# A change to a kernel

A Trainium2 kernel in Tile. Each change is traced through the code before it is run; then its result is given, and at the end why.

## The inputs

From the reference program:

~~~python
D_MODEL = 1024
BATCH = 1
SEQ = 1024
DEPTH = 1
DEC_BATCH = 8
DEC_SEQ = 1
PAST_LEN = 256
PAGE_SIZE = 128
N_HEADS = 16
HEAD_DIM = 64
KV_HEADS = 4
Q_PER_KV = N_HEADS // KV_HEADS
ATTN_SCALE = HEAD_DIM ** -0.5
IDX_HEADS = 8
IDX_DIM = 64
IDX_SCALE = IDX_DIM ** -0.5
IDX_W_SCALE = IDX_HEADS ** -0.5
TOPK_MAX = 256
QBLK = 128
D_SGU = D_MODEL
SGU_GROUPS = 8
SGU_CH = D_SGU // SGU_GROUPS
CHUNK = 128
D_FF = 4 * D_MODEL
PLE_DIM = 256
EPS = 1e-6
IN_SPLITS = (N_HEADS * HEAD_DIM, KV_HEADS * HEAD_DIM, KV_HEADS * HEAD_DIM,
             IDX_HEADS * IDX_DIM, IDX_DIM, IDX_HEADS, D_SGU, D_SGU, D_MODEL, D_MODEL)
IN_WIDTH = sum(IN_SPLITS)
kernel_name = "dsa_gmlp_gated_hybrid_step"
_first_inputs = setup_inputs
_narrow_inputs = setup_inputs
~~~

The reference program's inputs, by name, type and shape:

~~~text
x_prompt: float32 [1, 1024, 1024]
x_sample: float32 [8, 1, 1024]
cache_k: float32 [1, 20, 128, 4, 64]
cache_v: float32 [1, 20, 128, 4, 64]
cache_kidx: float32 [1, 20, 128, 64]
page_table: int32 [8, 2]
p_prompt: float32 [1, 1, 1024, 256]
p_sample: float32 [1, 8, 1, 256]
g_mix: float32 [1, 1024]
w_in: float32 [1, 1024, 6216]
g_q: float32 [1, 64]
g_k: float32 [1, 64]
g_sgu: float32 [1, 1024]
w_s: float32 [1, 8, 128, 128]
b_s: float32 [1, 8, 128]
w_o: float32 [1, 1024, 1024]
g_ffn: float32 [1, 1024]
w_up: float32 [1, 1024, 4096]
w_down: float32 [1, 4096, 1024]
g_ple: float32 [1, 1024]
w_pg: float32 [1, 1024, 1024]
w_p: float32 [1, 256, 1024]
~~~

## The kernel

This version passes the check below. Parts that the changes do not touch are left out, as marked.

~~~python
from contextlib import ExitStack
import concourse.bass as bass
import concourse.tile as tile
from concourse import mybir
from concourse._compat import with_exitstack
from concourse.masks import make_identity
F32 = mybir.dt.float32
F32R = mybir.dt.float32r
I32 = mybir.dt.int32
AF = mybir.ActivationFunctionType
ALU = mybir.AluOpType
PSUM = bass.MemoryType.PSUM
DRAM = bass.MemoryType.DRAM
P = 128
D = 1024
S = 1024
NB = 8
T = S + NB
G = T // 3
KC = D // P
NT = S // P
HQ = 16
HKV = 4
HD = 64
HI = 8
PAST = 256
NPG = 2
LD = PAST + 1
TOPK = 256
TOPK_D = 64
FFB = 8
TH = T // 2
TQ = T // 4
DOWN = [FFB - 1] + list(range(FFB - 1))
EPS = 1e-6
NG, FILL = 2, 3.0
LAT, LAT2, SLACK, S_FIRST, T_LAST = 180.0, 60.0, 0.0, 1.5, 0.1
NSLOT = 37
AHEAD = {"q": -800.0, "k": -800.0, "v": -800.0, "ga": -800.0, "vb": -800.0, "u": -1500.0}
GROUP_NS = 3530.0
TAKEN = -3.2e38
FUTURE = -3.0e38
BETWEEN = -3.1e38
HIDE = -1e30
GROUPS = [(0, G), (G, 2 * G), (2 * G, 3 * G)]
LATE = [(TOPK, TOPK + (T - TOPK) // 2), (TOPK + (T - TOPK) // 2, T)]
class Counted:
    def __init__(self, eng, count):
        self._eng, self._count = eng, count
    def __getattr__(self, name):
        fn = getattr(self._eng, name)
        def call(*args, **kw):
            self._count(name, args, kw)
            return fn(*args, **kw)
        return call
@with_exitstack
def step_kernel(ctx, tc, xT, pT, w_in, w_o, w_up, w_down, w_pg, w_p, gv, gqk, wsT, b_s,
                cache_k, cache_v, cache_ki, pages, yT, kT, kiT, v_nat, vn_nat, vnsT):
    nc = tc.nc
    act, pool, sp = nc.scalar, nc.gpsimd, nc.sync
    clock = {"pe": 0.0, "dve": 0.0, "pump": False}
    def columns(ap):
        n = 1
        for d in ap.shape[1:]:
            n *= d
        return n
    def count_pe(name, args, kw):
        if name == "transpose":
            clock["pe"] += 108.0
        else:
            n = columns(args[2])
            clock["pe"] += n / 2.4 + 3.0 if args[2].dtype == F32R else max(n / 0.6, 215.0)
    def count_dve(name, args, kw):
        out = kw.get("in_values") if name == "match_replace" else kw.get("in_") if name == "max" else None
        if out is None:
            out = kw["out"] if "out" in kw else args[0]
        if not clock["pump"]:
            clock["dve"] = max(clock["dve"], clock["pe"])
        clock["dve"] += 1.05 * columns(out) + 70.0
    pe, dve = Counted(nc.tensor, count_pe), Counted(nc.vector, count_dve)
    cst = ctx.enter_context(tc.tile_pool(name="cst", bufs=1))
    big = ctx.enter_context(tc.tile_pool(name="slots", bufs=1))
    sml = ctx.enter_context(tc.tile_pool(name="small", bufs=1))
    ps = ctx.enter_context(tc.tile_pool(name="ps", bufs=1, space=PSUM))
    drm = ctx.enter_context(tc.tile_pool(name="drm", bufs=1, space=DRAM))
    ctx.enter_context(tc.manual_schedule())
    def slot(name, shape=(P, T), dt=F32):
        return big.tile(list(shape), dt, name=name, tag="s", bufs=NSLOT)
    def part(name):
        return big.tile([P, G], F32, name=name, tag="part", bufs=3)
    def wide(name, dt=F32):
        return big.tile([P, KC, T], dt, name=name, tag="wide", bufs=1)
    def small(name, shape, dt=F32, bufs=1):
        return sml.tile(list(shape), dt, name=name, tag=name, bufs=bufs)
    def bank(name):
        return ps.tile([P, 512], F32, name=name, tag="mm", bufs=4)
    def bank2(name):
        return ps.tile([P, 1024], F32, name=name, tag="big", bufs=2)
# ... lines 99 to 101 left out
    def later(n, fn):
        deferred.append([n, fn])
    def pump(ahead):
        clock["pump"] = True
        while background and clock["dve"] < clock["pe"] + GROUP_NS + ahead:
            try:
                if next(background[0]) is None:
                    break
            except StopIteration:
                background.pop(0)
        clock["pump"] = False
    paced = []
    tiny = []
    def drip():
        if tiny:
            tiny.pop(0)()
    def tick(ahead=None):
        for gen in list(paced):
            if next(gen, None) is None:
                paced.remove(gen)
        due = []
# ... lines 123 to 126 left out
        for d in due:
            deferred.remove(d)
            d[1]()
        while tiny:
            drip()
        if ahead is not None:
            pump(ahead)
    def flush():
        while deferred or tiny:
            while tiny:
                drip()
            tick()
    plan = [(w_in[c], KC, pool if c > 1 else dve) for c in range(w_in.shape[0])]
    plan += [(w_o[c], KC, dve) for c in range(KC)]
    plan += [(w_up[4 * f + c], KC, dve) for f in range(FFB) for c in (0, 2, 1, 3)]
    at_pg = len(plan)
    plan += [(w_pg[c], KC, dve) for c in range(KC)]
    pauses = (w_in.shape[0], at_pg)
    raws, halves = {}, {}
    at = [0]
    def load_weight(n):
        if n < len(plan) and n not in raws:
            src, k, _ = plan[n]
            raws[n] = slot("wraw", [P, k, P])
            sp.dma_start(out=raws[n], in_=src)
    def split_weight(n):
        if n < len(plan) and n not in halves:
            load_weight(n)
            _, k, eng = plan[n]
            hi = slot("whi", [P, k, P], F32R)
            lo = slot("wlo", [P, k, P], F32R)
            act.copy(hi, raws[n])
            eng.tensor_tensor(out=lo, in0=raws[n], in1=hi.bitcast(F32), op=ALU.subtract)
            halves[n] = (hi, lo)
    def weight():
        n = at[0]
        at[0] += 1
        split_weight(n)
        if n + 1 not in pauses:
            split_weight(n + 1)
            if n + 2 not in pauses:
                load_weight(n + 2)
        return halves.pop(n)
    def dense(A, groups=GROUPS, W=None, base=0):
        hi, lo = W or weight()
        n = len(A[0])
        for a, b in groups:
            p = bank("acc")
            for k in range(n):
                for w, x in ((hi, A[0]), (hi, A[1]), (lo, A[0])):
                    mm(p[:, :b - a], w[:, base + k, :], x[k][:, a:b],
                       start=(k == 0 and w is hi and x is A[0]), stop=(k == n - 1 and w is lo))
            yield a, b, p[:, :b - a]
    def dense_in_step(A, jobs, hook=None, lag=0, ks=range(KC)):
        n = len(A[0])
        for step in range(n + lag * (len(jobs) - 1)):
            for j, ((hi, lo), groups, outs) in enumerate(jobs):
                at_ = step - lag * j
                if not 0 <= at_ < n:
                    continue
                k = ks[at_]
                for w, x in ((hi, A[0]), (hi, A[1]), (lo, A[0])):
                    for (a, b), p in zip(groups, outs):
                        mm(p[:, :b - a], w[:, k, :], x[k][:, a:b],
                           start=(at_ == 0 and w is hi and x is A[0]), stop=(at_ == n - 1 and w is lo))
            if hook:
                hook(step)
        return [[(a, b, p[:, :b - a]) for (a, b), p in zip(groups, outs)] for _, groups, outs in jobs]
    def split_scaled(src, hi, lo, g):
        act.activation(hi, src, AF.Copy, scale=g)
        dve.scalar_tensor_tensor(out=lo, in0=src, scalar=g, in1=hi.bitcast(F32),
                                 op0=ALU.mult, op1=ALU.subtract)
    QT = T - 3 * 2 * P
    def token_sums(sq, sel, then, make, wait):
        p = make("hst")
        for j in range(4):
            mm(p[32 * j:32 * j + 32, :QT], sel, sq[:, 2 * P * j:2 * P * j + QT], start=True, stop=True)
        st = part("hss")
        act.copy(st[:, :QT], p[:, :QT])
        def turn():
            t = make("hsp")
            for n in range(2):
                pe.transpose(t[:, n * P:(n + 1) * P], st[:, n * P:(n + 1) * P], ident)
            pe.transpose(t[:NB, 2 * P:3 * P], st[:, 2 * P:QT], ident)
            then(t[:, :2 * P].rearrange("p (s j c) -> p j s c", s=2, j=4), t[:NB, 2 * P + 96:3 * P])
        wait(1, turn)
    def by_pairs(a):
        return a.rearrange("p (j s) -> p j s", s=2)
    def inv_rms(sq, n, name, then, make=bank2, wait=later):
        r = small(name, [P, NT + 1])
        pool.memset(r, 1.0)
        def power(prompt, new):
            dve.tensor_scalar(by_pairs(r[:, :NT]), prompt[:, :, :, 0], 1.0 / n, EPS, op0=ALU.mult, op1=ALU.add)
            dve.tensor_scalar(r[:NB, NT:], new[:, 0:1], 1.0 / n, EPS, op0=ALU.mult, op1=ALU.add)
            pool.tensor_tensor(out=r, in0=r, in1=half[:, :NT + 1], op=ALU.pow)
            then(r)
        token_sums(sq, ones, power, make, wait)
    def along_tokens(r, name):
        R = slot(name)
        p = bank2("rb")
        for t in range(NT):
            pe.transpose(p[:, t * P:(t + 1) * P], r[:, t:t + 1].to_broadcast([P, P]), ident)
        q = bank2("rbd")
        pe.transpose(q[:, :NB], r[:NB, NT:NT + 1].to_broadcast([NB, P]), ident[:NB, :NB])
        act.copy(R[:, :S], p)
        act.copy(R[:, S:], q[:, :NB])
        return R
    def across(out, col):
        n = col.shape[0]
        mm(out, col.to_broadcast([n, 64]), ident[:n, :n], start=True, stop=True)
# ... lines 237 to 239 left out
    sp.dma_start(out=raws[0][:, :FIRST], in_=w_in[0][:, :FIRST])
    gvt = cst.tile([P, 4, KC], F32, name="gvt")
    act.dma_start(out=gvt, in_=gv)
    for a, b in GROUPS:
        sp.dma_start(out=x0s[0][:, a:b], in_=xT[0][:, a:b])
    sp.dma_start(out=x0s[1], in_=xT[1])
    sp.dma_start(out=raws[0][:, FIRST:], in_=w_in[0][:, FIRST:])
    for k in range(2, KC):
        if k == W1_AT:
            load_weight(1)
        sp.dma_start(out=x0s[k], in_=xT[k])
    load_weight(2)
    gqkt = cst.tile([P, 2], F32, name="gqkt")
    sp.dma_start(out=gqkt, in_=gqk)
    ident = cst.tile([P, P], F32, name="ident")
    make_identity(nc, ident)
    ones = cst.tile([P, 32], F32, name="ones")
    pool.memset(ones, 1.0)
    half = cst.tile([P, 18], F32, name="half")
    pool.memset(half, -0.5)
    pair = cst.tile([P, 32], F32, name="pair")
# ... lines 261 to 264 left out
    for _ in range(WARM):
        mm(warm[:, :P], ident, ident, start=True, stop=True)
    halves[0] = slot("whi", [P, KC, P], F32R), slot("wlo", [P, KC, P], F32R)
    def split_first(ks):
        hi, lo = halves[0]
        act.copy(hi[:, ks], raws[0][:, ks])
        dve.tensor_tensor(out=lo[:, ks], in0=raws[0][:, ks], in1=hi[:, ks].bitcast(F32), op=ALU.subtract)
    def square_input(k):
        if k % 2:
            act.activation(x0s[k], x0s[k], AF.Square)
        else:
            pool.tensor_tensor(out=x0s[k], in0=x0s[k], in1=x0s[k], op=ALU.mult)
# ... lines 277 to 295 left out
    X = (xh, xl)
    gq8 = cst.tile([P, 1], F32, name="gq8")
# ... lines 298 to 306 left out
    def split_heads(q, a, b, p, then=None):
        for h in range(2):
            o = 64 * h
            act.copy(q[h][o:o + 64, a:b], p[o:o + 64])
        if then:
            then()
        for h in range(2):
            o, x = 64 * h, 64 - 64 * h
            dve.tensor_tensor(out=q[h][x:x + 64, a:b], in0=p[o:o + 64], in1=q[h][o:o + 64, a:b].bitcast(F32),
                              op=ALU.subtract)
    def index_queries(c, a, b, p):
        split_heads(qis[2 * c:2 * c + 2], a, b, p)
        if b == T:
            dve.tensor_copy(dqi[:, c, :], p[:, b - a - NB:])
    def input_norm():
        inv_rms(accsq, D, "r_x", lambda r: (norm.update(r=r), later(1, input_norm_along)))
    def input_norm_along():
        norm["R"] = along_tokens(norm["r"], "R_x")
        norm["r2"], norm["r2w"] = small("r2", [P, NT + 1]), small("r2w", [P, NT + 1])
        dve.tensor_tensor(out=norm["r2"], in0=norm["r"], in1=norm["r"], op=ALU.mult)
        dve.tensor_scalar(norm["r2w"], norm["r2"], HI ** -0.5 * HD ** -0.5, None, op0=ALU.mult)
        later(1, index_keys)
        later(2, index_weights)
    def index_keys():
        dve.tensor_tensor(out=kis[0:64, :], in0=kraw[0:64, :], in1=norm["R"][0:64, :], op=ALU.mult)
        sp.dma_start(out=kiT, in_=kis[0:64, :])
        pool.tensor_copy(kid, kis[0:64, S:])
        kih, kil = slot("kih", dt=F32R), slot("kil", dt=F32R)
        key_split.extend([kih, kil])
        act.copy(kih[0:64, :], kis[0:64, :])
        act.copy(kih[64:128, :], kis[0:64, :])
        dve.tensor_tensor(out=kil[0:64, :], in0=kis[0:64, :], in1=kih[0:64, :].bitcast(F32), op=ALU.subtract)
        act.copy(kil[64:128, :], kil[0:64, :].bitcast(F32))
    def index_weights():
        r2w = norm["r2w"]
        p = bank2("wit")
        for t in range(NT):
            pe.transpose(p[:, t * 64:(t + 1) * 64], kraw[64:128, t * P:(t + 1) * P], ident[64:128, 64:128])
        pe.transpose(p[:NB, 512:576], kraw[64:128, S:T], ident[64:128, 64:128])
        dve.tensor_tensor(out=wi[:, :NT, :], in0=p[:, :512].rearrange("p (t c) -> p t c", c=64)[:, :, :HI],
                          in1=r2w[:, :NT].unsqueeze(2).to_broadcast([P, NT, HI]), op=ALU.mult)
        dve.tensor_tensor(out=wi[:NB, NT, :], in0=p[:NB, 512:512 + HI],
                          in1=r2w[:NB, NT:].to_broadcast([NB, HI]), op=ALU.mult)
    at[0] = 2
# ... lines 351 to 363 left out
    r, R, r2 = norm["r"], norm["R"], norm["r2"]
# ... lines 365 to 367 left out
    def mask_tile(i):
        L = (i + 1) * P
        if i not in (2, 4):
            return slot("mask", [P, L])
        if not packs:
            packs[0] = slot("mask", [P, 1024])
        return packs[0][:, :L] if i == 2 else packs[0][:, 1024 - L:]
    def score_tiles(tiles):
        behind = None
        n = 0
        for i in tiles:
            L = (i + 1) * P
# ... lines 380 to 390 left out
                def behind(m=m, rl=rl, h=h, i=i, L=L):
                    if h == 0:
                        dve.tensor_scalar(m, rl, wi[:, i, h:h + 1], None, op0=ALU.mult)
                    else:
                        dve.scalar_tensor_tensor(out=m, in0=rl, scalar=wi[:, i, h:h + 1], in1=m,
                                                 op0=ALU.mult, op1=ALU.add)
                    if h == HI - 1:
                        pool.affine_select(out=m[:, L - P:], in_=m[:, L - P:], pattern=[[-1, P]],
                                           compare_op=ALU.is_ge, fill=FUTURE, base=0, channel_multiplier=1)
                        scored.add(i)
# ... lines 401 to 406 left out
    def take_round(m, rows=P):
        m8 = small("m8", [P, 8], bufs=4)
        dve.max(out=m8[:rows], in_=m)
        return lambda: dve.match_replace(out=m, in_to_replace=m8[:rows], in_values=m, imm_value=TAKEN)
    steps_done = {}
    def left(tiles):
        return TOPK // 4 + 2 - steps_done.get(tiles, 0)
    def take_tiles(tiles):
        while not all(i in scored for i in tiles):
            yield None
        for _ in range(TOPK // 8):
# ... lines 418 to 431 left out
    msgu_d = drm.tile([P, NT, T], F32, name="msgu_d")
    sga_d = drm.tile([P, NT, T], F32, name="sga_d")
    q_d = drm.tile([2, P, KC, S], F32, name="q_d")
    ks_d = drm.tile([HKV // 2, 2, P, S], F32, name="ks_d")
    def head_scale(sq, f, then=None):
        def sums():
            pool.memset(f, 1.0)
            token_sums(sq, pair, factor, bank, later)
        def factor(prompt, new):
            dve.tensor_tensor(out=f[:, :NT].rearrange("p (j s) h -> p j s h", s=2), in0=prompt[:, :, :, :2],
                              in1=by_pairs(r2[:, :NT]).unsqueeze(3).to_broadcast([P, NT // 2, 2, 2]), op=ALU.mult)
            dve.tensor_tensor(out=f[:NB, NT], in0=new[:, :2], in1=r2[:NB, NT:].to_broadcast([NB, 2]), op=ALU.mult)
            dve.tensor_scalar(f, f, 1.0 / HD, EPS, op0=ALU.mult, op1=ALU.add)
            pool.tensor_tensor(out=f, in0=f, in1=half.rearrange("p (t h) -> p t h", h=2), op=ALU.pow)
        def scale():
            dve.tensor_tensor(out=f, in0=f, in1=r.unsqueeze(2).to_broadcast([P, NT + 1, 2]), op=ALU.mult)
            if then:
                then()
# ... lines 450 to 453 left out
    def square_heads(c, sq, a, b, p):
        act.activation(sq[:, a:b], p, AF.Square)
        if b == T:
            act.copy(dq[:, c, :], p[:, S - a:])
# ... lines 458 to 514 left out
        sp.dma_start(out=v_nat[:S, c * P:(c + 1) * P].rearrange("(n p) c -> p n c", p=P), in_=vt)
# ... lines 516 to 521 left out
    def project_values():
        for c in range(HKV // 2):
            vr = slot("vr")
            for a, b, p in dense(X):
                act.copy(vr[:, a:b], p)
                tick(AHEAD["v"])
            later(3, lambda c=c, vr=vr: value_block(c, vr))
    od = small("od", [P, KC, NB])
    def decode():
        pt = small("pt", [P, NB * NPG], I32)
        sp.dma_start(out=pt, in_=bass.AP(tensor=pages.tensor, offset=pages.offset, ap=[[0, P], [1, NB * NPG]]))
# ... lines 533 to 536 left out
        def page(out, cache, j):
            pool.indirect_dma_start(out=out, out_offset=None, in_=cache,
                                    in_offset=bass.IndirectOffsetOnAxis(ap=idx[:, j:j + 1], axis=0))
# ... lines 540 to 551 left out
        wd = drm.tile([NB, HI], F32, name="wd")
        sp.dma_start(out=wd, in_=wi[:NB, NT, :])
        wc = small("wc", [NB * HI, 1])
        sp.dma_start(out=wc, in_=wd.rearrange("b (h o) -> (b h) o", o=1))
# ... lines 556 to 622 left out
        def gather(b, cache):
            pgs[b] = t = slot("pg", [P, 4, HKV * HD])
            for j in range(4):
                page(t[:, j, :], cache, b * NPG + j)
# ... lines 627 to 697 left out
        for _ in range(4):
# ... lines 699 to 718 left out
        sp.dma_start(out=sga_d[:, g, :], in_=sg)
# ... lines 720 to 733 left out
    sp.dma_start(out=wst, in_=wsT)
# ... lines 735 to 737 left out
    sp.dma_start(out=bh, in_=bass.AP(tensor=b_s.tensor, offset=b_s.offset, ap=[[0, P], [1, NT * P]]))
    later(4, lambda: act.activation(bh, bh, AF.Copy, scale=0.5))
    w00 = small("w00", [P, NT])
    sp.dma_start(out=w00, in_=bass.AP(tensor=wsT.tensor, offset=wsT.offset, ap=[[0, P], [P, NT]]))
# ... lines 742 to 745 left out
    def value_norm():
        inv_rms(vacc, D, "r_v", lambda r: (rv.__setitem__(0, r), later(1, more)))
        def more():
            pd = bank2("rvd")
            pe.transpose(pd[:, :NB], rv[0][:NB, NT:].to_broadcast([NB, P]), ident[:NB, :NB])
            act.copy(rvd, pd[:, :NB])
            mix_in(0)
    mixed = {}
    def mix_in(g):
        vg = vba[:, g, :]
        p = bank2("vt")
        for n in range(NT):
            pe.transpose(p[:, n * P:(n + 1) * P], vg[:, n * P:(n + 1) * P], ident)
        vn = slot("vn", [P, NT, P])
        dve.tensor_tensor(out=vn, in0=p.rearrange("p (n c) -> p n c", c=P),
                          in1=rv[0][:, :NT].unsqueeze(2).to_broadcast([P, NT, P]), op=ALU.mult)
        sp.dma_start(out=vn_nat[:, g * P:(g + 1) * P].rearrange("(n p) c -> p n c", p=P), in_=vn)
        dve.tensor_tensor(out=vnd[:, g, :], in0=vg[:, S:], in1=rvd, op=ALU.mult)
        later((1, 4, 2)[(g > 0) + (g == NT - 1)], lambda: mix_out(g, vn))
    def mix_out(g, vn):
        p = bank2("mix")
        for n in range(NT):
            mm(p[:, n * P:(n + 1) * P], vn[:, n, :], wst[:, g, :], start=True, stop=True)
        mixed[g] = mx = slot("mx")
        dve.scalar_tensor_tensor(out=mx[:, :S].rearrange("p (n t) -> p n t", t=P),
                                 in0=p.rearrange("p (n t) -> p n t", t=P), scalar=0.5,
                                 in1=bh[:, g, :].unsqueeze(1).to_broadcast([P, NT, P]),
                                 op0=ALU.mult, op1=ALU.add)
        dve.tensor_scalar(mx[:, S:], vnd[:, g, :], w00[:, g:g + 1], bh[:, g, 0:1], op0=ALU.mult, op1=ALU.add)
    khd, kld = {}, {}
    def load_keys(c):
        o = (c % 2) * 64
        for n, d in enumerate((khd, kld)):
            d[c] = slot("kh", [P, S], F32R)
            for x in (0, 64):
                sp.dma_start(out=d[c].bitcast(F32)[x:x + 64], in_=ks_d[c // 2, n, o:o + 64])
    qsts = {}
    def load_queries(i):
        qsts[i] = [slot("qst", [P, KC, P], F32R) for _ in range(2)]
        for h in range(2):
            sp.dma_start(out=qsts[i][h].bitcast(F32), in_=q_d[h, :, :, i * P:(i + 1) * P])
    order = [7, 0, 4, 3, 5, 1, 6, 2]
    us = {}
    def sgu_u(g):
        us[g] = u = slot("u")
        for a, b, p in dense(X):
            dve.tensor_tensor(out=u[:, a:b], in0=p, in1=R[:, a:b], op=ALU.mult)
            act.activation(u[:, a:b], u[:, a:b], AF.Gelu_apprx_tanh)
            tick(AHEAD["u"])
    def sgu_gate(g, groups=GROUPS, W=None):
        u, mx = us.pop(g), mixed.pop(g)
        for a, b, p in dense(X, groups, W):
            sg = part("sg")
            dve.tensor_tensor(out=sg, in0=p, in1=R[:, a:b], op=ALU.mult)
            act.activation(sg, sg, AF.Tanh, scale=0.5)
            dve.scalar_tensor_tensor(out=mx[:, a:b], in0=sg, scalar=1.0, in1=mx[:, a:b],
                                     op0=ALU.add, op1=ALU.mult)
            tick(AHEAD["u"])
        if groups is GROUPS:
            later(2, lambda: gate_out(g, u, mx))
        return u, mx
    def gate_out(g, u, mx):
        pool.tensor_tensor(out=u, in0=u, in1=mx, op=ALU.mult)
        sp.dma_start(out=msgu_d[:, g, :], in_=u)
# ... lines 810 to 825 left out
    sp.dma_start(out=vnsT, in_=vnd)
# ... lines 827 to 836 left out
        def __init__(self, eng, ns, fn, deps=(), prio=0.0, lag=0.0):
            self.eng = (eng,) if isinstance(eng, str) else eng
            self.ns = ns if isinstance(ns, tuple) else (ns,)
            self.fn, self.prio, self.lag = fn, prio, lag
            self.deps = [d for d in deps if d is not None]
            self.end = None
            self.on = None
            ops.append(self)
        def start(self, n, free):
            t = free[self.eng[n]]
            for d in self.deps:
                t = max(t, d.end + d.lag + (LAT if d.on != self.eng[n] else 0.0 if d.on == "PE" else LAT2))
            return t
    def emit():
        free = dict.fromkeys(engines, 0.0)
        todo = list(ops)
        while todo:
# ... lines 854 to 864 left out
            o.fn(engines[o.on])
            todo.remove(o)
        return max(free.values())
    prev = None
    for a, b in GROUPS[NG:]:
        rest = {}
        def project(eng, k, a, b, rest):
            if k == 0:
                rest["p"] = bank("acc")
            hi, lo = W_last
            for w, x in ((hi, X[0]), (hi, X[1]), (lo, X[0])):
                mm(rest["p"][:, :b - a], w[:, k, :], x[k][:, a:b], start=(k == 0 and w is hi and x is X[0]),
                   stop=(k == KC - 1 and w is lo))
        def scaled(eng, a, b, rest):
            rest["sg"] = part("sg")
            eng.tensor_tensor(out=rest["sg"], in0=rest["p"][:, :b - a], in1=R[:, a:b], op=ALU.mult)
        def gate(eng, rest):
            eng.activation(rest["sg"], rest["sg"], AF.Tanh, scale=0.5)
        def times(eng, a, b, rest):
            eng.scalar_tensor_tensor(out=mx_last[:, a:b], in0=rest["sg"], scalar=1.0, in1=mx_last[:, a:b],
                                     op0=ALU.add, op1=ALU.mult)
        for k in range(KC):
            prev = Op("PE", 441.0, lambda e, k=k, a=a, b=b, rest=rest: project(e, k, a, b, rest), [prev], FILL)
        o = Op("DVE", 430.0, lambda e, a=a, b=b, rest=rest: scaled(e, a, b, rest), [prev], -9.0)
        o = Op("ACT", 380.0, lambda e, rest=rest: gate(e, rest), [o], -9.0)
# ... lines 890 to 896 left out
    for tiles in pairs:
        rounds = [i for i in tiles if i not in done]
        if rounds:
            gen = takers[tiles]
# ... lines 901 to 909 left out
    def query_ops(i, deps, prio):
        q_ops[i] = [Op("SP", 120.0, lambda e: load_queries(i), deps, prio, lag=3000.0 if deps else 6000.0)]
    def unit_ops(n, i, c):
        L = (i + 1) * P
# ... lines 914 to 920 left out
        def load(eng):
            env["ga"], env["ms"] = small("ga", [P, 2, P], bufs=3), small("ms", [P, 2, P], bufs=3)
            eng.dma_start(out=env["ga"], in_=sga_d[:, 2 * c:2 * c + 2, cols])
            eng.dma_start(out=env["ms"], in_=msgu_d[:, 2 * c:2 * c + 2, cols])
        ld = Op("SP", 120.0, load, [back3, gated_out if c == HKV - 1 else None], prio, lag=3000.0)
        def scores(eng, hs):
            room = bank2("sc")
            for n, h in enumerate(hs):
                p = env["sc", h] = room[:, 512 * n:] if n else room
                lhs = qsts[i][h % 2][:, 2 * c + h // 2, :]
                for a in range(0, L, 512):
                    b = min(L, a + 512)
                    mm(p[:, a:b], lhs, khd[c][:, a:b], start=True, stop=False)
                    mm(p[:, a:b], lhs, kld[c][:, a:b], start=False, stop=True)
        def masked(eng, h):
            if h == 0:
                env["mx"], env["sum"] = small("mx4", [P, 8], bufs=4), small("sm4", [P, 4], bufs=4)
            if h % per == 0:
                env["room"] = slot("p", [P, per, L])
            s = env["room"][:, h % per, :]
            env["p"].append(s)
            eng.tensor_tensor_reduce(out=s, in0=env["sc", h][:, :L], in1=mask[i], scale=1.0, scalar=FUTURE,
                                     op0=ALU.add, op1=ALU.max, accum_out=env["mx"][:, h:h + 1])
        def bias(eng, h):
            sc = s_q[:, 2 * c + h // 2, i, h % 2:h % 2 + 1]
            eng.scalar_tensor_tensor(out=env["mx"][:, 4 + h:5 + h], in0=env["mx"][:, h:h + 1], scalar=-1.0, in1=sc,
                                     op0=ALU.mult, op1=ALU.mult)
        def exponential(eng, h):
            s = env["p"][h]
            sc = s_q[:, 2 * c + h // 2, i, h % 2:h % 2 + 1]
            eng.activation(s, s, AF.Exp, bias=env["mx"][:, 4 + h:5 + h], scale=sc, accum_out=env["sum"][:, h:h + 1])
        exps = []
        some = 2 if L <= 512 else 1
# ... lines 954 to 964 left out
        def inverse(eng):
            rc = small("rc4", [P, 4], bufs=2)
            eng.reciprocal(rc, env["sum"])
            env["rx"] = small("rx", [P, 4, 64], bufs=1)
            eng.tensor_copy(env["rx"], rc.unsqueeze(2).to_broadcast([P, 4, 64]))
        iv = Op("DVE", 430.0, inverse, exps + [back2], prio + 0.2)
        def along(eng):
            env["po"] = bank("po")
            for a in range(2):
                eng.transpose(env["po"][:, 256 + a * P:256 + (a + 1) * P],
                              env["rx"][:, 2 * a:2 * a + 2].rearrange("p a b -> p (a b)"), ident)
        def gated(eng):
            env["g2"] = small("g2", [P, 2, P], bufs=2)
            eng.tensor_tensor(out=env["g2"], in0=env["po"][:, 256:].rearrange("p (a t) -> p a t", a=2),
                              in1=env["ga"], op=ALU.mult)
        al = Op("PE", 220.0, along, [iv, back2], prio + 0.2)
        gt = Op("DVE", 340.0, gated, [al, ld], prio + 0.2)
        def turn(eng, j):
            env["pp", j] = pp = bank("pp")
            for h in range(4):
                eng.transpose(pp[:, h * P:(h + 1) * P], env["p"][h][:, j * P:(j + 1) * P], ident)
        def keep(eng, j):
            env["pt", j] = pt = big.tile([P, 2, 2, P], F32, name="pt", tag="pt", bufs=3)
            src = env["pp", j].rearrange("p (a b t) -> p a b t", a=2, b=2)
            if eng is act:
                eng.copy(pt, src)
            else:
                eng.tensor_copy(pt, src)
        def values(eng, j):
            pt = env["pt", j]
            for h in range(2):
                mm(env["po"][h * 64:(h + 1) * 64, :256], vts[c // 2][:, j, (c % 2) * HD:(c % 2 + 1) * HD],
                   pt[:, :, h, :], start=(j == 0), stop=(j == i))
# ... lines 998 to 1007 left out
        def merge(eng):
            eng.tensor_tensor(out=env["g2"], in0=env["po"][:, :256].rearrange("p (a t) -> p a t", a=2),
                              in1=env["g2"], op=ALU.mult)
        def add(eng):
            eng.tensor_tensor(out=m[:, 2 * c:2 * c + 2, cols], in0=env["g2"], in1=env["ms"], op=ALU.add)
        mg = Op("DVE", 340.0, merge, [pv_ops[-1]], prio - 0.5)
        ends.append(Op("Pool", 700.0, add, [mg], prio))
    for n, (i, c) in enumerate(units):
        if i not in q_ops:
            query_ops(i, [lasts[n - 4]] if n >= 4 else [], n - 8.0)
        unit_ops(n, i, c)
    def new_rows(eng):
        ga, ms = small("gad", [P, KC, NB]), small("msd", [P, KC, NB])
        sp.dma_start(out=ga, in_=sga_d[:, :, S:])
        sp.dma_start(out=ms, in_=msgu_d[:, :, S:])
        eng.tensor_tensor(out=od, in0=od, in1=ga, op=ALU.mult)
        eng.tensor_tensor(out=m[:, :, S:], in0=od, in1=ms, op=ALU.add)
    new = Op("Pool", 500.0, new_rows, [lasts[2], gated_out], 2.0)
    Op("SP", 60.0, lambda e: load_weight(at[0]), [lasts[-8]], 0.0)
    mh, ml = [None] * KC, [None] * KC
    def m_hi(eng, k):
        mh[k] = slot("mh", dt=F32R)
        eng.copy(mh[k], m[:, k, :])
    def m_lo(eng, k):
        ml[k] = slot("ml", dt=F32R)
        eng.tensor_tensor(out=ml[k], in0=m[:, k, :], in1=mh[k].bitcast(F32), op=ALU.subtract)
    sw = Op("ACT", 950.0, lambda e: split_weight(at[0]), [lasts[-5]], len(units) - 5.0, lag=1000.0)
    for k in range(KC):
        done_ = [e for e, (i, c) in zip(ends, units) if c == k // 2] + [new]
        hi = Op("ACT", 960.0, lambda e, k=k: m_hi(e, k), done_ + [sw], len(units) - 4.0 + k // 2 + 1.5)
        Op("DVE", 1150.0, lambda e, k=k: m_lo(e, k), [hi], len(units) - 4.0 + k // 2 + 1.5)
    emit()
    x1_d = drm.tile([P, KC, T], F32, name="x1_d")
# ... lines 1041 to 1043 left out
    for k in range(KC):
        sp.dma_start(out=x1[k], in_=xT[k])
    def in_step(A, hook=None, W=None, ks=range(KC)):
        return dense_in_step(A, [(W or weight(), GROUPS, [bank("acc") for _ in GROUPS])], hook, ks=ks)[0]
    class Norm:
        def __init__(self, gi, name, x):
            self.gi, self.name, self.x = gi, name, x
            self.hi, self.lo = [None] * KC, [None] * KC
            self.acc = slot("acc")
            self.n = 0
        def square(self, k):
            self.n += 1
            if self.n == 1:
                act.activation(self.acc, self.x[k], AF.Square)
            else:
                sq = slot("sq")
                act.activation(sq, self.x[k], AF.Square)
                eng = dve if self.n == KC else pool
                eng.tensor_tensor(out=self.acc, in0=self.acc, in1=sq, op=ALU.add)
        def split(self, k):
            self.hi[k], self.lo[k] = slot("nh", dt=F32R), slot("nl", dt=F32R)
            split_scaled(self.x[k], self.hi[k], self.lo[k], gvt[:, self.gi, k:k + 1])
        def keep(self, r):
            self.r = r
        def hook(self, k):
            if k == 3:
                inv_rms(self.acc, D, "r_" + self.name, self.keep, wait=lambda n, fn: setattr(self, "turn", fn))
            if k == 4:
                self.turn()
            if k == KC - 1:
                self.R = along_tokens(self.r, "R_" + self.name)
    M = (mh, ml)
    n1 = Norm(2, "1", x1)
    for k in range(KC):
        for a, b, p in (dense(M) if k else in_step(M, W=W0)):
            dve.tensor_tensor(out=x1[k][:, a:b], in0=p, in1=x1[k][:, a:b], op=ALU.add)
        sp.dma_start(out=x1_d[:, k, :], in_=x1[k])
        if k < 6:
            n1.square(k)
            n1.split(k)
    for k in (6, 7):
        n1.split(k)
        n1.square(k)
    X1 = (n1.hi, n1.lo)
    h_d = drm.tile([FFB - 1, 7, 2, P, 2, TH], F32, name="h_d")
    e_d = drm.tile([P, KC, T], F32, name="e_d")
    hw = wide("hw")
    own_ops = {}
    pieces = []
    def operands(f, j, row):
        b11, b12 = hw[:, row, :TH], hw[:, row, TH:]
        b21, b22 = hw[:, row + 1, :TH], hw[:, row + 1, TH:]
        t1, t2 = hw[:, row + 2, :TH], hw[:, row + 2, TH:]
        t3, t4 = hw[:, row + 3, :TH], hw[:, row + 3, TH:]
        def less(out, x, y):
            return lambda: dve.tensor_tensor(out=out, in0=x, in1=y, op=ALU.subtract)
        def keep(i, src):
            def piece():
                op = slot("hop", [P, 2, TH], F32R)
                act.copy(op[:, 0], src)
                dve.tensor_tensor(out=op[:, 1], in0=src, in1=op[:, 0].bitcast(F32), op=ALU.subtract)
                if f == DOWN[0]:
                    own_ops[i, j] = op
                else:
                    sp.dma_start(out=h_d[f, i, :, :, j, :].rearrange("h p t -> p h t"), in_=op.bitcast(F32))
            return piece
        return [keep(0, b11), less(t1, b12, b11), keep(1, t1), keep(2, b21), keep(3, b22), less(t3, b22, b12),
                keep(4, t3), less(t2, b22, t1), keep(5, t2), less(t4, b21, t2), keep(6, t4)]
    for f in range(FFB):
        for j in range(2):
            row = 4 * j
            for q, c in enumerate((j, j + 2)):
                h = hw[:, row + q, :]
                for a, b, p in (dense(X1) if f + j + q else in_step(X1, n1.hook)):
                    z = part("z")
                    act.activation(z, p, AF.Relu)
                    pool.tensor_tensor(out=h[:, a:b], in0=z, in1=z, op=ALU.mult)
                    for _ in range(2):
                        if pieces:
                            pieces.pop(0)()
            while pieces:
                pieces.pop(0)()
            pieces = operands(f, j, row)
    R2 = n1.R
    pool.tensor_tensor(out=R2, in0=R2, in1=R2, op=ALU.mult)
    def embed(g, between=None):
        ph, pl = [], []
        for k in range(2):
            e = slot("pe")
            sp.dma_start(out=e, in_=pT[k])
            h, l = slot("ph", dt=F32R), slot("pl", dt=F32R)
            act.copy(h, e)
            dve.tensor_tensor(out=l, in0=e, in1=h.bitcast(F32), op=ALU.subtract)
            ph.append(h)
            pl.append(l)
        raw = slot("pwraw", [P, 4, 2, P])
        hi, lo = slot("pwhi", [P, 4, 2, P], F32R), slot("pwlo", [P, 4, 2, P], F32R)
        sp.dma_start(out=raw, in_=w_p[4 * g:4 * g + 4].rearrange("c p k m -> p c k m"))
        act.copy(hi, raw)
        dve.tensor_tensor(out=lo, in0=raw, in1=hi.bitcast(F32), op=ALU.subtract)
        def project():
            for n in range(4):
                e = slot("e")
                for a, b, p in dense((ph, pl), W=(hi[:, n], lo[:, n])):
                    act.activation(e[:, a:b], p, AF.Copy, scale=0.5)
                sp.dma_start(out=e_d[:, 4 * g + n, :], in_=e)
        return project
    steps = [(f, o) for f in DOWN for o in range(4)]
    draw, dhalf, ds = {}, {}, {}
    def down_load(n):
        if n < len(steps):
            f, o = steps[n]
            draw[n] = slot("draw", [P, 4, 2, P])
            sp.dma_start(out=draw[n], in_=w_down[f, o])
    def down_sums(n):
        if n < len(steps):
            w = draw[n]
            a11, a12, a22, a21 = (w[:, q] for q in range(4))
            ds[n] = s_ = slot("ds", [P, 4, 2, P])
            pool.tensor_tensor(out=s_[:, 0], in0=a21, in1=a22, op=ALU.add)
            pool.tensor_tensor(out=s_[:, 1], in0=s_[:, 0], in1=a11, op=ALU.subtract)
            pool.tensor_tensor(out=s_[:, 2], in0=a11, in1=a21, op=ALU.subtract)
            pool.tensor_tensor(out=s_[:, 3], in0=a12, in1=s_[:, 1], op=ALU.subtract)
    def down_hi(n, part_):
        if n < len(steps):
            src = ds[n] if part_ else draw[n][:, :3]
            k = 4 if part_ else 3
            hi = slot("dhi", [P, k, 2, P], F32R)
            act.copy(hi, src)
            dhalf[n, part_] = [hi, None]
    def down_lo(n, part_):
        if n < len(steps):
            src = ds.pop(n) if part_ else draw[n][:, :3]
            k = 4 if part_ else 3
            hi = dhalf[n, part_][0]
            lo = slot("dlo", [P, k, 2, P], F32R)
            dve.tensor_tensor(out=lo, in0=src, in1=hi.bitcast(F32), op=ALU.subtract)
            dhalf[n, part_][1] = lo
    ops = {DOWN[0]: own_ops}
    def load_op(f, i):
        if f is None:
            return
        hl = [slot("hop", [P, 2, TH], F32R) for _ in range(2)]
        for h in range(2):
            sp.dma_start(out=hl[h].bitcast(F32), in_=h_d[f, i, h])
        d = ops.setdefault(f, {})
        for j in range(2):
            d[i, j] = (hl[0][:, j], hl[1][:, j])
    def right(f, i, j):
        op = ops[f][i, j]
        return op if isinstance(op, tuple) else (op[:, 0], op[:, 1])
    class Pair:
        def __init__(self, name, one):
            self.one = one
            if one:
                t = bank2(name)
                self.at = [t[:, 512 * s:512 * s + TQ] for s in range(2)]
                self.all = t.rearrange("p (s c) -> p s c", s=2)[:, :, :TQ]
            else:
                self.at = [bank(name)[:, :TQ] for _ in range(2)]
        def to(self, out, first):
            views = [(out.rearrange("p (s c) -> p s c", s=2), self.all)] if self.one else \
                [(out[:, TQ * s:TQ * s + TQ], self.at[s]) for s in range(2)]
            for o, p in views:
                if first:
                    act.copy(o, p)
                else:
                    dve.tensor_tensor(out=o, in0=p, in1=o, op=ALU.add)
    def product(n, f, i, w, pair, start):
        hi, lo = dhalf[n, w[0]]
        hi, lo = hi[:, w[1]], lo[:, w[1]]
        for j in range(2):
            xh, xl = right(f, i, j)
            for l, x in ((hi, xh), (hi, xl), (lo, xh)):
                for s in range(2):
                    mm(pair.at[s], l[:, j, :], x[:, TQ * s:TQ * s + TQ],
                       start=(start and j == 0 and l is hi and x is xh),
                       stop=(j == 1 and l is lo), skip_group_check=not start)
    A11, A12, A22 = (0, 0), (0, 1), (0, 2)
    S1, S2, S3, S4 = (1, 0), (1, 1), (1, 2), (1, 3)
    down_load(0)
    down_load(1)
    first_embed = embed(0)
    down_sums(0)
    for part_ in range(2):
        down_hi(0, part_)
        down_lo(0, part_)
    first_embed()
    while pieces:
        pieces.pop(0)()
    acc = wide("acc")
    u2s = [slot("u2", [P, 2, TH]) for _ in range(2)]
    n2 = None
    for n, (f, o) in enumerate(steps):
        down_load(n + 2)
        first, last = f == DOWN[0], f == DOWN[-1]
        follows = None if last else DOWN[DOWN.index(f) + 1]
        c11, d12 = acc[:, 2 * o, :TH], acc[:, 2 * o, TH:]
        c21, c22 = acc[:, 2 * o + 1, :TH], acc[:, 2 * o + 1, TH:]
        u2 = u2s[o // 2][:, o % 2]
        if o == 1:
            for i in range(2):
                load_op(follows, i)
        if last and o == 0:
            n2 = Norm(3, "2", [acc[:, 2 * (k % 4) + k // 4, :] for k in range(KC)])
        if last:
            xr = [slot("xr") for _ in range(2)]
            for h in range(2):
                sp.dma_start(out=xr[h], in_=x1_d[:, o + 4 * h, :])
        def free(i):
            if o == 3 and i > 1:
                load_op(follows, i)
        a = Pair("pa", True)
        product(n, f, 0, A11, a, True)
        a.to(u2, first)
        d = Pair("pd", True)
        product(n, f, 1, S1, d, True)
        d.to(c22, first)
        down_sums(n + 1)
        down_hi(n + 1, 0)
        product(n, f, 2, A12, a, False)
        a.to(c11, first)
        free(2)
        product(n, f, 3, S4, d, False)
        d.to(d12, first)
        free(3)
        down_lo(n + 1, 0)
        down_hi(n + 1, 1)
        c = Pair("pc", False)
        product(n, f, 4, S3, c, True)
        c.to(c22, False)
        free(4)
        b = Pair("pb", False)
        product(n, f, 5, S2, b, True)
        b.to(u2, False)
        free(5)
        down_lo(n + 1, 1)
        product(n, f, 6, A22, c, False)
        c.to(c21, first)
        free(6)
        dhalf.pop((n, 0))
        dhalf.pop((n, 1))
        draw.pop(n)
        if o == 3:
            ops.pop(f)
        if last:
            dve.tensor_tensor(out=d12, in0=d12, in1=u2, op=ALU.add)
            both = acc[:, 2 * o + 1, :].rearrange("p (s c) -> p s c", s=2)
            dve.tensor_tensor(out=both, in0=both, in1=u2.unsqueeze(1).to_broadcast([P, 2, TH]), op=ALU.add)
            for h in range(2):
                k = o + 4 * h
                x = n2.x[k]
                dve.tensor_tensor(out=x, in0=x, in1=R2, op=ALU.mult)
                (pool if o < 3 else dve).tensor_tensor(out=x, in0=x, in1=xr[h], op=ALU.add)
                n2.square(k)
            for k in ((), (0, 4), (1, 5), ())[o]:
                n2.split(k)
    last_embed = embed(1)
    load_weight(at_pg)
    load_weight(at_pg + 1)
    for k in (2, 6, 3, 7):
        n2.split(k)
    split_weight(at_pg)
    last_embed()
    X2 = (n2.hi, n2.lo)
    x2 = n2.x
    for k in range(KC):
        e = slot("e")
        sp.dma_start(out=e, in_=e_d[:, k, :])
        z = slot("y")
        for a, b, p in (dense(X2) if k else in_step(X2, n2.hook, ks=[0, 4, 1, 5, 2, 6, 3, 7])):
            dve.tensor_tensor(out=z[:, a:b], in0=p, in1=n2.R[:, a:b], op=ALU.mult)
            act.activation(z[:, a:b], z[:, a:b], AF.Tanh, scale=0.5)
            dve.scalar_tensor_tensor(out=z[:, a:b], in0=z[:, a:b], scalar=1.0, in1=e[:, a:b],
                                     op0=ALU.add, op1=ALU.mult)
            eng = dve if k == KC - 1 else pool
            eng.tensor_tensor(out=z[:, a:b], in0=z[:, a:b], in1=x2[k][:, a:b], op=ALU.add)
            if k == KC - 1:
                sp.dma_start(out=yT[k][:, a:b], in_=z[:, a:b])
        if k < KC - 1:
            sp.dma_start(out=yT[k], in_=z)
def kernel(x_prompt, x_sample, cache_k, cache_v, cache_kidx, page_table, p_prompt, p_sample, g_mix, w_in,
           g_q, g_k, g_sgu, w_s, b_s, w_o, g_ffn, w_up, w_down, g_ple, w_pg, w_p):
    import numpy as np
    import concourse.bacc as bacc
    from concourse.bass_utils import run_bass_kernel_spmd
    def lay(a):
        return np.ascontiguousarray(np.asarray(a))
    def chunks(w):
        k, m = w.shape
        return lay(w.reshape(k // P, P, m // P, P).transpose(2, 1, 0, 3))
    def feature_major(a, b):
        a = np.concatenate([np.asarray(a).reshape(S, -1), np.asarray(b).reshape(NB, -1)], 0)
        return lay(a.T.reshape(-1, P, T))
# ... lines 1338 to 1344 left out
    w_in_t = chunks(np.concatenate([first, wqi, wq, wk, wv, wga, wvb] + ugb, 1))
    wd = np.asarray(w_down)[0].reshape(FFB, 2, 2, P, 2, 4, P).transpose(0, 5, 3, 4, 1, 2, 6)
    wd = np.stack([wd[:, :, :, a, b] for a, b in ((0, 0), (0, 1), (1, 1), (1, 0))], 3)
    gvec = np.stack([np.asarray(g)[0].reshape(KC, P) for g in (g_mix, g_sgu, g_ffn, g_ple)], 0)
    ins = {
# ... lines 1350 to 1358 left out
        "gqk": lay(np.stack([np.tile(np.asarray(g)[0], 2) for g in (g_q, g_k)], 1)),
# ... lines 1360 to 1371 left out
    args = {n: nc.dram_tensor(n, a.shape, mybir.dt.from_np(a.dtype), kind="ExternalInput").ap()
            for n, a in ins.items()}
    args.update({n: nc.dram_tensor(n, s, F32, kind="ExternalOutput").ap() for n, s in outs.items()})
# ... lines 1375 to 1377 left out
    def token_major(a):
        return np.asarray(a).reshape(-1, T).T
# ... lines 1380 to 1389 left out
~~~

## The check

Each version is built for the chip and then run in the instruction-level simulator with its race detector on. The run must end, and the outputs must be finite and agree with the reference within bounds. A version can fail by a data race, a semaphore race, a deadlock, NaN or inf, wrong values, a read of memory that it has not written, or a refusal by the build. The simulator fills memory that was never written with NaN and refuses most reads of bytes that still belong to an earlier tile. Tile gives a tile its slot at its first write; tiles of one tag take their slots in the order in which the code first writes them, while other ready work may be reordered; a deadlock over slots is found when the kernel is built.

## Change 1, to the kernel above

~~~diff
--- before.py
+++ after.py
@@ -32,6 +32,7 @@
 TH = T // 2
 TQ = T // 4
 DOWN = [FFB - 1] + list(range(FFB - 1))
+X1_AT = 12
 EPS = 1e-6
 NG, FILL = 2, 3.0
 LAT, LAT2, SLACK, S_FIRST, T_LAST = 180.0, 60.0, 0.0, 1.5, 0.1
@@ -1109,24 +1110,7 @@
             return piece
         return [keep(0, b11), less(t1, b12, b11), keep(1, t1), keep(2, b21), keep(3, b22), less(t3, b22, b12),
                 keep(4, t3), less(t2, b22, t1), keep(5, t2), less(t4, b21, t2), keep(6, t4)]
-    for f in range(FFB):
-        for j in range(2):
-            row = 4 * j
-            for q, c in enumerate((j, j + 2)):
-                h = hw[:, row + q, :]
-                for a, b, p in (dense(X1) if f + j + q else in_step(X1, n1.hook)):
-                    z = part("z")
-                    act.activation(z, p, AF.Relu)
-                    pool.tensor_tensor(out=h[:, a:b], in0=z, in1=z, op=ALU.mult)
-                    for _ in range(2):
-                        if pieces:
-                            pieces.pop(0)()
-            while pieces:
-                pieces.pop(0)()
-            pieces = operands(f, j, row)
-    R2 = n1.R
-    pool.tensor_tensor(out=R2, in0=R2, in1=R2, op=ALU.mult)
-    def embed(g, between=None):
+    def embed(g):
         ph, pl = [], []
         for k in range(2):
             e = slot("pe")
@@ -1141,13 +1125,13 @@
         sp.dma_start(out=raw, in_=w_p[4 * g:4 * g + 4].rearrange("c p k m -> p c k m"))
         act.copy(hi, raw)
         dve.tensor_tensor(out=lo, in0=raw, in1=hi.bitcast(F32), op=ALU.subtract)
-        def project():
-            for n in range(4):
-                e = slot("e")
-                for a, b, p in dense((ph, pl), W=(hi[:, n], lo[:, n])):
-                    act.activation(e[:, a:b], p, AF.Copy, scale=0.5)
-                sp.dma_start(out=e_d[:, 4 * g + n, :], in_=e)
-        return project
+        def project(n):
+            e = slot("e")
+            for a, b, p in dense((ph, pl), W=(hi[:, n], lo[:, n])):
+                act.activation(e[:, a:b], p, AF.Copy, scale=0.5)
+                yield
+            sp.dma_start(out=e_d[:, 4 * g + n, :], in_=e)
+        return [project(n) for n in range(4)]
     steps = [(f, o) for f in DOWN for o in range(4)]
     draw, dhalf, ds = {}, {}, {}
     def down_load(n):
@@ -1179,6 +1163,27 @@
             lo = slot("dlo", [P, k, 2, P], F32R)
             dve.tensor_tensor(out=lo, in0=src, in1=hi.bitcast(F32), op=ALU.subtract)
             dhalf[n, part_][1] = lo
+    for f in range(FFB):
+        for j in range(2):
+            row = 4 * j
+            for q, c in enumerate((j, j + 2)):
+                h = hw[:, row + q, :]
+                for a, b, p in (dense(X1) if f + j + q else in_step(X1, n1.hook)):
+                    z = part("z")
+                    dve.tensor_tensor(out=z, in0=p, in1=n1.R[:, a:b], op=ALU.mult)
+                    act.activation(z, z, AF.Relu)
+                    pool.tensor_tensor(out=h[:, a:b], in0=z, in1=z, op=ALU.mult)
+                    for _ in range(2):
+                        if pieces:
+                            pieces.pop(0)()
+                if f == FFB - 1 and j and not q:
+                    first_embed = embed(0)
+                    down_load(0)
+                    down_load(1)
+                    down_sums(0)
+            while pieces:
+                pieces.pop(0)()
+            pieces = operands(f, j, row)
     ops = {DOWN[0]: own_ops}
     def load_op(f, i):
         if f is None:
@@ -1221,14 +1226,14 @@
                        stop=(j == 1 and l is lo), skip_group_check=not start)
     A11, A12, A22 = (0, 0), (0, 1), (0, 2)
     S1, S2, S3, S4 = (1, 0), (1, 1), (1, 2), (1, 3)
-    down_load(0)
-    down_load(1)
-    first_embed = embed(0)
-    down_sums(0)
-    for part_ in range(2):
-        down_hi(0, part_)
-        down_lo(0, part_)
-    first_embed()
+    for n in range(2):
+        pieces.pop(0)()
+    halving = [lambda i=i, part_=part_: i(0, part_) for part_ in range(2) for i in (down_hi, down_lo)]
+    for block in first_embed:
+        for _ in block:
+            for todo in (halving, pieces):
+                if todo:
+                    todo.pop(0)()
     while pieces:
         pieces.pop(0)()
     acc = wide("acc")
@@ -1246,10 +1251,11 @@
                 load_op(follows, i)
         if last and o == 0:
             n2 = Norm(3, "2", [acc[:, 2 * (k % 4) + k // 4, :] for k in range(KC)])
-        if last:
-            xr = [slot("xr") for _ in range(2)]
-            for h in range(2):
-                sp.dma_start(out=xr[h], in_=x1_d[:, o + 4 * h, :])
+        add_x1 = n - X1_AT if 0 <= n - X1_AT < KC else None
+        if add_x1 is not None:
+            xr = slot("xr")
+            r = 2 * ((o + 2) % 4) + add_x1 // 4
+            sp.dma_start(out=xr, in_=x1_d[:, r // 2 + 4 * (r % 2), :])
         def free(i):
             if o == 3 and i > 1:
                 load_op(follows, i)
@@ -1284,34 +1290,34 @@
         dhalf.pop((n, 0))
         dhalf.pop((n, 1))
         draw.pop(n)
+        if add_x1 is not None:
+            pool.tensor_tensor(out=acc[:, r, :], in0=acc[:, r, :], in1=xr, op=ALU.add)
         if o == 3:
             ops.pop(f)
         if last:
             dve.tensor_tensor(out=d12, in0=d12, in1=u2, op=ALU.add)
             both = acc[:, 2 * o + 1, :].rearrange("p (s c) -> p s c", s=2)
             dve.tensor_tensor(out=both, in0=both, in1=u2.unsqueeze(1).to_broadcast([P, 2, TH]), op=ALU.add)
-            for h in range(2):
-                k = o + 4 * h
-                x = n2.x[k]
-                dve.tensor_tensor(out=x, in0=x, in1=R2, op=ALU.mult)
-                (pool if o < 3 else dve).tensor_tensor(out=x, in0=x, in1=xr[h], op=ALU.add)
+            if o == 2:
+                last_embed = embed(1)
+            for k in (o, o + 4):
                 n2.square(k)
-            for k in ((), (0, 4), (1, 5), ())[o]:
-                n2.split(k)
-    last_embed = embed(1)
     load_weight(at_pg)
     load_weight(at_pg + 1)
-    for k in (2, 6, 3, 7):
-        n2.split(k)
-    split_weight(at_pg)
-    last_embed()
+    ks = [0, 4, 1, 5, 2, 6, 3, 7]
+    splits = [lambda k=k: n2.split(k) for k in ks]
+    splits.insert(1, lambda: split_weight(at_pg))
+    for block in last_embed:
+        for _ in block:
+            if splits:
+                splits.pop(0)()
     X2 = (n2.hi, n2.lo)
     x2 = n2.x
     for k in range(KC):
         e = slot("e")
         sp.dma_start(out=e, in_=e_d[:, k, :])
         z = slot("y")
-        for a, b, p in (dense(X2) if k else in_step(X2, n2.hook, ks=[0, 4, 1, 5, 2, 6, 3, 7])):
+        for a, b, p in (dense(X2) if k else in_step(X2, n2.hook, ks=ks)):
             dve.tensor_tensor(out=z[:, a:b], in0=p, in1=n2.R[:, a:b], op=ALU.mult)
             act.activation(z[:, a:b], z[:, a:b], AF.Tanh, scale=0.5)
             dve.scalar_tensor_tensor(out=z[:, a:b], in0=z[:, a:b], scalar=1.0, in1=e[:, a:b],
~~~

### Trace

1. The diff, in its order.
 - `X1_AT = 12` is new.
 - The up loop moves below the `down_*` helpers. `z` now gets `p * n1.R` on DVE, then an in-place Relu on ACT. `R2` and its squaring go.
 - `embed` returns four generators. Tags: slots `s` (37) and banks `mm` (4).
 - In the up loop, after f=7, j=1, q=0: `embed(0)`, `down_load(0)`, `down_load(1)`, `down_sums(0)`.
 - Before the down loop, two pieces run; then `halving` and `pieces` are interleaved with the embed groups.
 - x1 is added to one row of `acc` per step for n=12..19, through a single `xr` slot.
 - The last pass loses the R2 multiply, the x1 add and its `n2.split` calls; `embed(1)` moves into o=2.
 - After the loop, the splits are interleaved with the last embed. `ks` names the k order.

2. Is `n1.R` set before its first read? For f=j=q=0 the loop iterates over `in_step(X1, n1.hook)`, which runs all eight steps and returns a list before the body runs. The hook at k=7 sets `self.R`. The ACT copies into R are issued ahead of the first DVE multiply, and Tile orders that read after them.

3. New DVE operand legality: `in0=p` is a PSUM view of 344 columns, `in1=n1.R[:, a:b]` is SBUF with 344 columns, and `z` is a `part` tile [P, 344]. The Trainium skill allows VectorE one tensor input from PSUM, and there is exactly one. Relu in place on ACT follows, then Pool squares from SBUF only. Legal.

4. Algebra. Formerly the sum of relu(p)² products was multiplied by R². Now relu(p·R)² = R²·relu(p)², because R comes from a -0.5 power and is positive. The factor is per token column, and the seven operands are sums of blocks. Do blocks with different tokens mix before scaling? `less(t1, b12, b11)` subtracts token halves, and scaling before forming them keeps the bilinear identity. The down result already carries R², so dropping the final multiply is right.

5. Rows of the x1 add, by hand. n=12: o=0, r=4. n=13: r=6. n=14: o=2, r=0. n=15: r=2. n=16: add_x1=4, r=5. n=17: 7. n=18: 1. n=19: 3. Each row occurs once. The source index `r // 2 + 4 * (r % 2)` gives k=2 for r=4 and k=6 for r=5. `n2.x[k]` is row `2*(k%4)+k//4`: k=2 gives 4, k=6 gives 5. They match.

6. Could a later copy erase x1? `first` copies happen only for n=0..3. Afterwards c11, d12, c21 and c22 are only added to, with the final u2 added on top; nothing scales them. No row value is an input to another row (u2 has its own slots), so x1 enters each output once.

7. Race on row r? Step n writes rows 2o and 2o+1, while the add goes to rows of (o+2)%4. The Pool add and the DVE adds two steps away are accesses to the same tile, which Tile tracks. `xr` is read from `x1_d`, written after the o-projection. The product PSUM groups are unchanged.

8. Slots at the inserted block (f=7, j=1, q=0). Chunk at_pg-2 was taken by `weight()`, which also split at_pg-1; n+2 = at_pg is in `pauses`, so no third raw is loaded. Live: X1 16, R 1, next weight halves 2, and own hops after six pieces (keep 0, less, keep 1, keep 2, keep 3, less) 4: total 23. `embed(0)` adds pe 2, ph/pl 4, raw/hi/lo 3: 32. Two `draw` and one `ds`: 35. Current weight halves still held by PE would make 37, and their last reads are already issued. It fits.

9. During q=1 the other five pieces run (2, 2, 1) and write 3 more hops. Once pe and pwraw have been read: 16+1+2+7+4+2+2+1 = 35. Then X1, R and the weights end, leaving 16. The two pieces popped next take keep 0 and a subtraction. Each wait for a slot is on earlier work, so no cycle appears.

10. The interleaving has 4 blocks × 3 yields = 12 turns. `halving` has 4 entries in order hi0, lo0, hi1, lo1; `down_lo(0,1)` pops `ds` after `down_hi(0,1)` read it. `pieces` holds 11-2 = 9, finished within 12, and a drain loop follows. The lambdas bind `i` and `part_` by default arguments. All 14 `own_ops` exist before `product(0, 7, ...)`, and `acc = wide("acc")` comes after every `hw` read.

11. Is the `e_d` store kept? It follows the last yield; `for _ in block` exhausts each generator, so the store is emitted for every n, after all three column groups. In both cases the readers `e_d[:, k, :]` come later.

12. Slots in a middle down step with the new `xr`, taken at o=3: ops 14, follows 4, draws 3, ds 1, dhalf 8, u2 2, xr 1 = 33. `free(i)` loads two after product i has consumed the old two. Under 37.

13. Last pass: n=28..31. `n2.square(o)` and `square(o+4)` follow the u2 adds of rows 2o and 2o+1, and the x1 adds ended at n=19. After o=2: ops 14, dhalf 4, u2 2, n2.acc 1, embed 9, at most about 30 plus `sq` temporaries. Square count reaches 8 at k=7, as `hook` needs.

14. After the loop: 9 entries in `splits` (8 splits, one `split_weight(at_pg)` at position 1) against 12 turns, so all run before `X2` is used. Slots: 16 halves, 2 weight halves, 2 raws, embed 6, acc 1, `e` 1 or 2: about 29. PSUM: the embed groups use `mm` banks after the `pc`/`pb` pairs, whose reads are issued already.

15. Name shadowing: `r` becomes an integer in the down loop, while `scale()` in `head_scale` closes over the outer `r`. That deferred work belongs to the attention part, long before this loop, and `inv_rms` and `Norm.keep` use their own `r`. `first_embed` and `last_embed` are each set once before use. `R2` has no printed reader left.

16. Weighing: no fault was met. The tightest new access is the slot demand of step 8, closed by `pauses` holding at_pg and by the current weights' reads being issued earlier. The riskiest value change is the early x1 add, closed by rows only being added to after n=3. The forecast is a pass; left-out lines could only add a slot holder that is not visible.

Verdict before the run: it passes the check (chance of passing: 88 in 100).

### Result

The version passed the check. It also gave the right result on a Trainium2 chip.

## Why change 1 passed

A near version deadlocked:

~~~text
DeadlockException: Deadlock detected!
Tile dlo_17655 (needed by I-17656, InstTensorTensor from kernel.py::55) is waiting for a slot of tag 's' of pool 'slots' (bufs=37); all of that tag's slots are held by acc_17287, dhi_17464, dhi_17623, dlo_17496, draw_17425, ds_17618, hop_16914, hop_16915, hop_16918, hop_16919, hop_17200, hop_17201, hop_17217, hop_17218, hop_17241, hop_17242, hop_17261, hop_17262, hop_17281, hop_17282, nh_17427, nh_17492, nh_17586, nh_17651, nl_17428, nl_17493, nl_17587, nl_17652, ph_17405, ph_17411, pl_17406, pl_17412, pwhi_17416, pwlo_17417, u2_13844, wraw_17550, wraw_17552.
[cut]
~~~

From that version to this one:

~~~diff
--- before.py
+++ after.py
@@ -1260,6 +1260,4 @@
             if o == 3 and i > 1:
                 load_op(follows, i)
-        if last and o:
-            n2.split(o - 1)
         a = Pair("pa", True)
         product(n, f, 0, A11, a, True)
@@ -1276,6 +1274,4 @@
         d.to(d12, first)
         free(3)
-        if last and o:
-            n2.split(o + 3)
         down_lo(n + 1, 0)
         down_hi(n + 1, 1)
@@ -1303,18 +1299,17 @@
             both = acc[:, 2 * o + 1, :].rearrange("p (s c) -> p s c", s=2)
             dve.tensor_tensor(out=both, in0=both, in1=u2.unsqueeze(1).to_broadcast([P, 2, TH]), op=ALU.add)
-            if o == 0:
+            if o == 2:
                 last_embed = embed(1)
-            if o == 1:
-                load_weight(at_pg)
-                load_weight(at_pg + 1)
             for k in (o, o + 4):
                 n2.square(k)
-            for block in [last_embed.pop(0) for _ in range((0, 1, 1, 2)[o])]:
-                for _ in block:
-                    pass
-            if o == 2:
-                split_weight(at_pg)
-    for k in (3, 7):
-        n2.split(k)
+    load_weight(at_pg)
+    load_weight(at_pg + 1)
+    ks = [0, 4, 1, 5, 2, 6, 3, 7]
+    splits = [lambda k=k: n2.split(k) for k in ks]
+    splits.insert(1, lambda: split_weight(at_pg))
+    for block in last_embed:
+        for _ in block:
+            if splits:
+                splits.pop(0)()
     X2 = (n2.hi, n2.lo)
     x2 = n2.x
@@ -1323,5 +1318,5 @@
         sp.dma_start(out=e, in_=e_d[:, k, :])
         z = slot("y")
-        for a, b, p in (dense(X2) if k else in_step(X2, n2.hook, ks=[0, 4, 1, 5, 2, 6, 3, 7])):
+        for a, b, p in (dense(X2) if k else in_step(X2, n2.hook, ks=ks)):
             dve.tensor_tensor(out=z[:, a:b], in0=p, in1=n2.R[:, a:b], op=ALU.mult)
             act.activation(z[:, a:b], z[:, a:b], AF.Tanh, scale=0.5)
~~~

The place where the near version broke is slot tag `s` (37) in the last down pass, at o == 2. The near version's message lists 14 hop, 4 nh, 4 nl, 2 ph, 2 pl, pwhi, pwlo, 2 wraw, 2 dhi, and one each of dlo, draw, ds, u2 and acc: exactly 37. The refused tile is the `dlo` of `down_lo(n + 1, 0)` for step 31.

Sixteen of those come from the lines that differ: eight from `n2.split(o - 1)` and `n2.split(o + 3)`, six from `embed(1)` at o == 0, two from `load_weight` at o == 1. The nh and nl tiles live until the gate matmuls.

The cycle is likely this, as the message names no pair. The DVE subtraction waits for a slot. `c.to(c22, False)` stands behind it on DVE. `product(n, f, 6, A22, c, False)` needs that bank read, and it is the last reader of dhi_17464 and dlo_17496.

The passing version calls `embed(1)` only at the end of o == 2 and splits after the loop. The same point therefore holds 21 of the listed tiles, and the subtraction gets its slot. The deciding rule comes from the message and the stated check: a first write needs a free slot of its tag, and a cycle is refused at build.

The trace in hindsight. The forecast was right. Step 13 decided it, by counting the last pass with no splits and `embed(1)` late. Its "u2 2" is false: `u2s[0]` serves only o = 0 and 1, so one remains after o = 2 and the sum is 29. Step 12's "draws 3" is false: `draw[n]` is last read in step n-1, so two are live and the sum is 32. Step 16's "tightest new access is the slot demand of step 8" agrees with the counts for this version, 35 to 37 there against 29 and the `sq` temporaries after o = 2. No run tests step 8 alone; the near version shows only that the last pass deadlocks when more long-lived tiles are moved into it. The result settles the doubts on fit, the scaling by R and the x1 rows. No deciding step rested on left-out lines.

To carry over. When long-lived split tiles, embed operands or weight loads move into a loop sharing their slot tag, count the holders at each first write inside the last pass, and check whether the blocked engine also carries the read that frees a slot, or a read that the freeing one waits for.
